# A change to a kernel

A Trainium2 kernel in raw Bass. Each change is traced through the code before it is run; then its result is given, and at the end why.

## The inputs

From the reference program:

~~~python
D_MODEL = 1024
BATCH = 1
SEQ = 256
DEPTH = 2
MEM_TOKENS = 256
GRID_W = 64
A_HEADS = 4
A_HEAD_DIM = D_MODEL // 8
A_WIDTH = A_HEADS * A_HEAD_DIM
A_CONV = 5
A_CHUNK = 128
B_HEADS = 8
B_HEAD_DIM = D_MODEL // 16
B_WIDTH = B_HEADS * B_HEAD_DIM
NA_ROWS = 8
NA_COLS = 16
C_HEADS = 8
C_HEAD_DIM = D_MODEL // 16
C_WIDTH = C_HEADS * 2 * C_HEAD_DIM
Q_BLOCK = 128
X_HEADS = 4
X_HEAD_DIM = D_MODEL // X_HEADS
FFN_HIDDEN = -(-8 * D_MODEL // (3 * 256)) * 256
ROPE_THETA = 10000.0
LN_EPS = 1e-5
DEEPNORM_ALPHA = (2 * DEPTH) ** 0.25
DEEPNORM_BETA = (8 * DEPTH) ** -0.25
N_EVEN = (DEPTH + 1) // 2
N_ODD = DEPTH // 2
EVEN_IN = 4 * A_WIDTH + 4 * A_HEADS + 3 * B_WIDTH
STATE_NEG = -1e30
MEM_LEN = 256
BLOCK_Q = 128
H_A = 8
DH_A = 64
DC_A = 128
H_IDX = 8
DH_IDX = 64
TOPK_MAX = 256
H_SB = 8
DH_SB = 64
C_CONV = 512
CONV_W = 3
W_A = H_A * DH_A
W_SB = H_SB * DH_SB
W_BRANCH = 512
N_BRANCH = 3
H_X = 4
DH_X = 128
D_FF = 2816
N_BUCKETS = 32
MAX_DISTANCE = 128
N_LN = 4
def setup_inputs(seed=0):
    out = dict(first_inputs(seed))
    for name, value in second_inputs(seed + 1).items():
        if name != "x":
            out[name + "_2"] = value
    return out
def setup_inputs(seed=0):
    import zlib
    import numpy as np
    out = dict(_drawn_inputs(seed))
    spreads = {}
    factors = {'even_rpb': 8.0,
     'odd_lambda': 6.864,
     'odd_subln_g': 7.336,
     'b_gate_2': 8.0,
     'kv_norm_g_2': 8.0,
     'rel_bias_2': 8.0}
    for name, (base, spread) in spreads.items():
        noise = np.random.default_rng([zlib.crc32(name.encode()), seed]).standard_normal(out[name].shape)
        drawn = base * np.exp(spread * noise) if base else spread * noise
        out[name] = __import__('jax').numpy.asarray(drawn.astype(out[name].dtype))
    for name, factor in factors.items():
        out[name] = (out[name] * factor).astype(out[name].dtype)
    return out
~~~

## The kernel

This version passes the check below. Parts that the changes do not touch are left out, as marked.

~~~python
from contextlib import ExitStack
import numpy as np
import concourse.bass as bass
from concourse import mybir
F32 = mybir.dt.float32
F32R = mybir.dt.float32r
ALU = mybir.AluOpType
ACT = mybir.ActivationFunctionType
AX = mybir.AxisListType.X
P = 128
D = 1024
KC = D // P
S = 256
TB = S // P
TILE = 2048
RAW, PARTS = 3, 3
FFN = 2816
HC = FFN // P
ALPHA = 4.0 ** 0.25
EPS = 1e-5
NEG = -1e30
LAM_INIT = 0.8 - 0.6 * float(np.exp(-0.3))
TOPK = 64
FOUND = -3e38
BUCKETS = 32
ROWS = {"even_conv_w": 0, "b_gate_2": 40, "conv_w_2": 88, "kv_norm_g_2": 112, "odd_subln_g": 114}
N_ROWS = 115
CONST = {}
CONST_W = 0
# ... lines 30 to 34 left out
def shape_constants():
# ... lines 36 to 40 left out
    qc, kc = (i % 64)[:, None], (np.arange(S) % 64)[None, :]
# ... lines 42 to 54 left out
    c["cos"] = np.tile(np.cos(ang), (4, 1))
    c["sin"] = np.tile(np.sin(ang), (4, 1))
# ... lines 57 to 70 left out
def program(nc, ctx, A, out, LAST=14):
    def sb(name, shape, dt=F32, on=None):
        return (on or ctx).enter_context(nc.sbuf_tensor(name, shape, dt))
    def sem(name):
        return ctx.enter_context(nc.semaphore(name))
    x = sb("x", [P, TB, D])
    z = sb("z", [P, TB, D])
    xh = sb("xh", [P, KC, S], F32R)
    xl = sb("xl", [P, KC, S], F32R)
# ... lines 80 to 90 left out
    gb = sb("gb", [P, 2, D])
# ... lines 92 to 98 left out
    mv = sb("mv", [P, TB, 4])
# ... lines 100 to 182 left out
    rpb_d = nc.dram_tensor("rpb_rows", [64, 8 * 7 * P], F32, kind="Internal").ap()
    bias_d = nc.dram_tensor("bias_rows", [P, 8 * 512], F32, kind="Internal").ap()
    ps = [ctx.enter_context(nc.psum_tensor(f"bank{b}", [P, 512], F32)) for b in range(8)]
# ... lines 186 to 190 left out
    def sig(name):
        if name not in named:
            named[name] = sem(name)
        return named[name]
    weight_tiles = []
    where = {}
# ... lines 197 to 199 left out
    halves = {}
    def result(name):
        b, n, _, _ = where[name]
        return ps[b], b, n
    SUB = []
# ... lines 205 to 210 left out
    STICK_GATES = {6: 0, 8: 1}
    LATENT_GATES = {-1: 2, 1: 3, 2: 4, 4: 5, 5: 6, 7: 7}
    def open_gate(k):
        return gs[:, k // 2 + 4 * (k % 2), :] if k < 8 else prob[:, k % 2, :]
    def ffn_weights(block_no, layer, which):
        if block_no == 1:
            return A["ffn_w_gu"][layer], A["ffn_w_down"][layer]
        return A["ffn_w_in_2"][layer, which], A["ffn_w_out_2"][layer, which]
    def norm_of(j):
        kind, blk, layer, which = SUB[j]
        if blk == 1:
            return A["ln_g"][layer, j % 3], A["ln_b"][layer, j % 3], 1.0
        n = (j - 6) % 4
        return A["ln_g_2"][layer, n], A["ln_b_2"][layer, n], 0.5 if kind == "ffn" else 1.0
    def cross_of(blk, layer):
        if blk == 1:
            return A["mem"][0], A["mem_wq"][layer], A["mem_wkv"][layer], A["mem_wo"][layer], 2
        return A["mem_2"][0], A["xa_wq_2"][layer], A["xa_wkv_2"][layer], A["xa_wo_2"][layer], 1
    def cross_after(j):
        return j + 1 < LAST and SUB[j + 1][0] == "cross"
    half_names, copies, in_banks, mem_start = [], [], [], {}
    def await_halves(eng, n):
        eng.wait_ge(sig("part_high"), n)
        b, _, _, freed = where[half_names[n - 1]] if in_banks[n - 1] else (None,) * 4
        if in_banks[n - 1]:
            eng.wait_ge(bank_free[b], freed)
        else:
            eng.wait_ge(sig("part_low"), copies[n - 1])
    block = ctx.enter_context(nc.Block())
    @block.tensor
    def _(pe):
        owed = [0]
        def mm(o, a, b, start, stop, full=None, transpose=False):
            ins = pe.transpose(o, a, b) if transpose else pe.matmul(o, a, b, start=start, stop=stop)
            if full is not None:
                bank = where[full][0]
                where[full][2] = len(weight_tiles) - 1
                ins.then_inc(bank_full[bank], 1)
            elif owed[0]:
                ins.then_inc(sig("weights_used"), owed[0])
                owed[0] = 0
        def take(name, ring="work", frees=1):
            b = turn[ring] % 4 + (4 if ring == "work" else 0)
            turn[ring] += 1
            if given[b]:
                pe.wait_ge(bank_free[b], given[b])
            given[b] += frees
            uses[b] += 1
            assert name not in where, name
            where[name] = [b, uses[b], 0, given[b]]
            return ps[b]
        def await_read(*names):
            for name in names:
                pe.wait_ge(bank_free[where[name][0]], where[name][3])
        def weights(pieces, nk):
            n = len(weight_tiles)
            w = sum(piece.shape[-1] for piece in pieces)
            weight_tiles.append((pieces, nk, w))
            pe.wait_ge(sig("w_high"), n + 1)
            pe.wait_ge(sig("w_low"), n + 1)
            s = n % PARTS
            return (wh[:, s, 0:nk * w].rearrange("p (k c) -> p k c", k=nk),
                    wl[:, s, 0:nk * w].rearrange("p (k c) -> p k c", k=nk))
        def three(o, ah, al, bh, bl, first, last, full=None):
            mm(o, ah, bl, first, False)
            mm(o, al, bh, False, False)
            mm(o, ah, bh, False, last, full)
        def parts(name, in_bank=True):
            halves[name] = len(halves)
            half_names.append(name)
            copies.append((copies[-1] if copies else 0) + (not in_bank))
            in_banks.append(in_bank)
        def await_parts(n=None):
            await_halves(pe, len(halves) if n is None else n)
        def proj_T(name, pieces, nk, sh, sl, k0=0, ring="work", frees=1):
            h, l = weights(pieces, nk)
            o = take(name, ring, frees)
            for m in range(2):
                for k in range(nk):
                    c = slice(m * P, m * P + P)
                    three(o[:, m * S:m * S + S], h[:, k, c], l[:, k, c], sh[:, k0 + k, :], sl[:, k0 + k, :],
                          k == 0, k == nk - 1, name if m == 1 and k == nk - 1 else None)
            owed[0] += 1
        def proj_N(names, W, c0, width, k_total, sh, sl, ring="work", frees=1, need=None):
            o = [take(name, ring, frees) for name in names]
            per = min(TILE // width, k_total)
            for k0 in range(0, k_total, per):
                nk = min(per, k_total - k0)
                if need:
                    need(k0 + nk)
                h, l = weights([W[k0 * P:(k0 + nk) * P, c0:c0 + width]], nk)
                for t in range(TB):
                    for k in range(nk):
                        tok = slice(t * P, t * P + P)
                        last = k0 + k == k_total - 1
                        three(o[t][:, 0:width], sh[:, k0 + k, tok], sl[:, k0 + k, tok], h[:, k, :], l[:, k, :],
                              k0 + k == 0, last, names[t] if last else None)
                owed[0] += 1
        def to_T(name, src, ring="work"):
            o = take(name, ring)
            for c in range(4):
                mm(o[:, c * P:c * P + P], src[:, c * P:c * P + P], ident[:, :], True, True,
                   name if c == 3 else None, transpose=True)
        def x_to_T(i):
            for t in range(TB):
                if i == 0:
                    pe.wait_ge(sig("x_loaded"), 16)
                for half in range(2):
                    if i:
                        pe.wait_ge(sig("x_ready"), 4 * (i - 1) + 2 * t + half + 1)
                    to_T(("xT", i, t, half), x[:, t, half * 512:half * 512 + 512])
                    parts(("xT", i, t, half))
        def mem_to_T(j):
            mem_no[0] += 1
            pe.wait_ge(sig("mem_loaded"), 16 * mem_no[0])
            for t in range(TB):
                for half in range(2):
                    to_T(("memT", j, t, half), mem_n[:, t, half * 512:half * 512 + 512])
                    parts(("memT", j, t, half))
        def out_proj(j, W, kc, sh, sl, need=None):
            for half in range(2):
                proj_N([("y", j, t, half) for t in range(TB)], W, half * 512, 512, kc, sh, sl, "acc", need=need)
                if half == 0 and cross_after(j):
                    mem_start[j + 1] = len(halves)
                    mem_to_T(j + 1)
            if cross_after(j):
                cross_kv(j + 1)
        def gate_tile(l_, k):
            n, i = divmod(k, 3)
            c0 = 4296 + 1024 * i + n * S
            proj_T(("bgate", l_, n, i), [A["w_mix_in_2"][l_][:, c0:c0 + S]], KC, xh, xl)
        def conv_tile(l_, i):
            what, c0 = (("cc", 3272), ("ch", 3784), ("cb", 2760))[i % 3]
            n = i // 3
            proj_T((what, l_, n), [A["w_mix_in_2"][l_][:, c0 + n * S:c0 + n * S + S]], KC, xh, xl)
            if what == "cb":
                parts(("yc", l_, n), in_bank=False)
        def cross_kv(j):
            _, blk, layer, _ = SUB[j]
            _, _, wkv, _, c = cross_of(blk, layer)
            await_parts()
            for n in range(2 * c):
                proj_T(("xk", j, n), [wkv[:, n * S:n * S + S]], KC, mh, ml)
            for half in range(c):
                proj_N([("xv", j, t, half) for t in range(TB)], wkv, 512 * c + half * 512, 512, KC, mh, ml)
        def transposed_probs(u, src):
            pe.wait_ge(sig("prob_ready"), unit[0] + u + 1)
            name = ("T", unit[0] + u)
            o = take(name)
            for kb in range(TB):
                for t in range(TB):
                    mm(o[:, kb * S + t * P:kb * S + t * P + P], src(t, kb), ident[:, :], True, True,
                       name if kb == 1 and t == 1 else None, transpose=True)
        def cross(j):
            _, blk, layer, _ = SUB[j]
            _, wq, _, wo, c = cross_of(blk, layer)
            await_parts()
            for n in range(2 * c):
                proj_T(("xq", j, n), [wq[:, n * S:n * S + S]], KC, xh, xl)
            await_read(*[(what, j, n) for what in ("xk", "xq") for n in range(2 * c)])
            await_read(*[("xv", j, t, half) for t in range(TB) for half in range(c)])
            for t in range(4 + 2):
# ... lines 373 to 381 left out
                if t >= 2:
# ... lines 383 to 385 left out
                    for i in range(c):
                        for kb in range(TB):
                            mm(o[:, i * S:i * S + S], xv[:, kb, (c * u + i) * P:(c * u + i + 1) * P],
                               probT[:, u % 2, kb * S:kb * S + S], kb == 0, kb == 1,
                               ("O", unit[0] + u) if i == c - 1 and kb == 1 else None)
                    parts(("O", unit[0] + u))
            unit[0] += 4
            await_parts()
            out_proj(j, wo, 4 * c, oh, ol)
        def ffn(j):
            _, blk, layer, which = SUB[j]
            wgu, wdown = ffn_weights(blk, layer, which)
            await_parts()
            base = len(halves)
            for q in range(HC // 2):
                proj_T(("gate", j, q), [wgu[:, q * S:q * S + S]], KC, xh, xl)
                proj_T(("up", j, q), [wgu[:, FFN + q * S:FFN + q * S + S]], KC, xh, xl)
                parts(("hid", j, q), in_bank=False)
            out_proj(j, wdown, HC, hh, hl, need=lambda k: await_parts(base + (k + 1) // 2))
        def even(j):
            W = A["even_w_in"][0]
            await_parts()
            h, l = weights([W[:, 2048:2064]], KC)
            o = take("gates")
            for t in range(TB):
# ... lines 411 to 490 left out
            def score(u):
                r = slice(64 * (u % 2), 64 * (u % 2) + 64)
                o = take(("S", unit[0] + u))
                for tb in range(TB):
                    mm(o[:, tb * S:tb * S + S], bq[r, u // 2, tb * P:tb * P + P], bk[r, u // 2, :], True, True,
                       ("S", unit[0] + u) if tb == 1 else None)
# ... lines 497 to 511 left out
            unit[0] += 8
            await_parts()
            out_proj(j, A["even_w_out"][0], KC, oh, ol)
        def heads_out(name, u, v_of, p_of):
            o = take(name, "acc") if u % 2 == 0 else ps[where[name][0]]
            r = slice(64 * (u % 2), 64 * (u % 2) + 64)
            for kb in range(TB):
                mm(o[r, 0:S], v_of(kb), p_of(kb), kb == 0, kb == 1, name if u % 2 and kb == 1 else None)
            if u % 2:
                parts(name)
        def odd(j):
            W = A["odd_w_in"][0]
            await_parts()
            pe.wait_ge(sig("odd_loaded"), 16)
            for n in range(8 + 1):
                if n < 8:
                    proj_T(("rp", n), [W[:, n * S:n * S + S]], KC, xh, xl)
                if n >= 1:
                    await_read(("rp", n - 1))
                    o = take(("rot", n - 1), "acc")
                    mm(o[:, :], oc[:, 0:P], rs[:, (n - 1) % 2, :], True, True, ("rot", n - 1))
            for half in range(2):
                proj_N([("dv", t, half) for t in range(TB)], W, 2048 + half * 512, 512, KC, xh, xl)
            await_read(*[("dv", t, half) for t in range(TB) for half in range(2)])
            pe.wait_ge(sig("rope_done"), 8)
            for t in range(8 + 2):
                if t < 8:
                    for c in range(2):
                        r = slice(64 * c, 64 * c + 64)
                        o = take(("S", unit[0] + t, c))
                        for tb in range(TB):
                            mm(o[:, tb * S:tb * S + S], rq[r, t, tb * P:tb * P + P], rq[r, 8 + t, :], True, True,
                               ("S", unit[0] + t, c) if tb == 1 else None)
                if 1 <= t <= 8:
                    u = t - 1
                    buf = (prob, logit)[u % 2]
                    transposed_probs(u, lambda tb, kb: buf[:, 0, tb * S + kb * P:tb * S + kb * P + P])
                if t >= 2:
                    u = t - 2
                    await_read(("T", unit[0] + u))
                    o = take(("O", unit[0] + u), "acc")
                    for tb in range(TB):
                        for kb in range(TB):
                            mm(o[:, tb * P:tb * P + P], probT[:, u % 2, kb * S + tb * P:kb * S + tb * P + P],
                               dv[:, kb, u * P:u * P + P], kb == 0, kb == 1,
                               ("O", unit[0] + u) if tb == 1 and kb == 1 else None)
            for u in range(8):
                pe.wait_ge(sig("diff_normed"), u + 1)
                o = take(("OT", u))
                for tb in range(TB):
                    mm(o[:, tb * P:tb * P + P], on[:, u, tb, :], ident[:, :], True, True,
                       ("OT", u) if tb == 1 else None, transpose=True)
                parts(("OT", u), in_bank=False)
            unit[0] += 8
            await_parts()
            out_proj(j, A["odd_w_out"][0], KC, oh, ol)
        def merge(j):
            _, _, l_, _ = SUB[j]
            W = A["w_mix_in_2"][l_]
            await_parts()
            proj_N([("ckv", l_, t) for t in range(TB)], W, 512, P, KC, xh, xl)
            h, l = weights([W[:, 1152:1216], W[:, 1152:1216], W[:, 1216:1224]], KC)
# ... lines 574 to 667 left out
            unit[0] += 8
            await_parts()
            for n in range(4):
                for i in range(3):
# ... lines 672 to 674 left out
                parts(("merged", l_, n), in_bank=False)
            await_parts()
            out_proj(j, A["w_mix_out_2"][l_], KC, oh, ol)
        unit = [0]
        mem_no = [0]
        tri_le, tri_ge = ec[:, 0:P], ec[:, P:2 * P]
        pe.wait_ge(sig("ident_loaded"), 16)
        x_to_T(0)
        pe.wait_ge(sig("rows_loaded"), 16 * 5)
        o = take("cols")
        mm(o[:, 0:N_ROWS], prow[0:N_ROWS, :], ident[0:N_ROWS, 0:N_ROWS], True, True, "cols", transpose=True)
        program_of = {"even": even, "odd": odd, "merge": merge, "cross": cross, "ffn": ffn}
        for j, (kind, _, _, _) in enumerate(SUB[:LAST]):
            program_of[kind](j)
            if j + 1 < LAST:
                x_to_T(j + 1)
    raw_done = []
    for n, (pieces, _, _) in enumerate(weight_tiles):
        raw_done.append(16 * len(pieces) + (raw_done[n - RAW] if n >= RAW else 0))
    def raw_tile(n):
        _, nk, w = weight_tiles[n]
        return raw[:, n % RAW, 0:nk * w]
    @block.scalar
    def _(act):
        tile = [0]
        step = [0]
        high_no = [0]
        unit = [0]
        def split_to(n):
            while tile[0] <= min(n, len(weight_tiles) - 1):
                t = tile[0]
                act.wait_ge(raw_full[t % RAW], raw_done[t])
                if t >= PARTS:
                    act.wait_ge(sig("weights_used"), t - PARTS + 1)
                _, nk, w = weight_tiles[t]
                act.activation(wh[:, t % PARTS, 0:nk * w], raw_tile(t), ACT.Copy).then_inc(sig("w_high"), 1)
                tile[0] += 1
        def ahead(name):
            split_to(where[name][2] + PARTS - 1)
        def get(name):
            b, n, _, _ = where[name]
            ahead(name)
            act.wait_ge(bank_full[b], n)
            return ps[b]
        def await_read(name):
            act.wait_ge(bank_free[where[name][0]], where[name][3])
        def free(name, ins):
            ins.then_inc(bank_free[where[name][0]], 1)
        def link(ins):
            step[0] += 1
            ins.then_inc(sig("act_step"), 1)
            act.wait_ge(sig("act_step"), step[0])
        def high(name, dst, src):
            assert halves[name] == high_no[0], name
            high_no[0] += 1
            act.activation(dst, src, ACT.Copy).then_inc(sig("part_high"), 1)
        def wait(name, n):
            act.wait_ge(sig(name), n)
        def quad(ap):
            return ap.rearrange("p (c s) -> p c s", c=4)
        def two(ap):
            return ap.rearrange("p (c s) -> p c s", c=2)
        def x_to_T(i):
            for t in range(TB):
                for half in range(2):
                    o = get(("xT", i, t, half))
                    high(("xT", i, t, half), xh[:, half * 4:half * 4 + 4, t * P:t * P + P], quad(o[:, :]))
        def norm(j):
            ahead(("y", j, 1, 1))
            for t in range(TB):
                wait("var_ready", 2 * j + t + 1)
                act.activation(mv[:, t, 2:3], mv[:, t, 1:2], ACT.Sqrt).then_inc(sig("std_ready"), 1)
        def out_proj(j):
            if cross_after(j):
                for t in range(TB):
                    for half in range(2):
                        name = ("memT", j + 1, t, half)
                        high(name, mh[:, half * 4:half * 4 + 4, t * P:t * P + P], quad(get(name)[:, :]))
            norm(j)
            if cross_after(j):
                c = cross_of(SUB[j + 1][1], 0)[4]
                for n in range(2 * c):
                    name = ("xk", j + 1, n)
                    o = get(name)
                    free(name, act.activation(xk[:, 2 * n:2 * n + 2, :], two(o[:, :]), ACT.Copy))
        def exps(g, src, dst, k0=0):
            for tb in range(TB):
                ins = act.activation(dst[:, tb * S:tb * S + S], src[:, tb * S:tb * S + S], ACT.Exp,
                                     bias=nmax[:, g % 2, k0 + tb:k0 + tb + 1],
                                     accum_out=psum_e[:, g % 2, k0 + tb:k0 + tb + 1])
            return ins
        def probs_T(g):
            name = ("T", g)
            o = get(name)
            free(name, act.activation(probT[:, g % 2, :], o[:, :], ACT.Copy))
        def softmax(n_units, biased, after=None):
# ... lines 771 to 788 left out
            unit[0] += n_units
        def cross(j):
            c = cross_of(SUB[j][1], 0)[4]
            for n in range(2 * c):
# ... lines 793 to 798 left out
            def after(u):
                name = ("O", base + u)
                o = get(name)
                high(name, oh[:, c * u:c * u + c, :], o[:, 0:c * S].rearrange("p (c s) -> p c s", c=c))
            softmax(4, False, after)
            out_proj(j)
        def ffn(j):
            for q in range(HC // 2 + 1):
                if q < HC // 2:
                    o = get(("gate", j, q))
                    free(("gate", j, q), act.activation(gate_s[:, q % 2, :], o[:, :], ACT.Silu))
                if q >= 1:
                    ahead(("up", j, q - 1))
                    await_read(("up", j, q - 1))
                    high(("hid", j, q - 1), hh[:, 2 * q - 2:2 * q, :], two(hid[:, (q - 1) % 2, :]))
            out_proj(j)
# ... lines 815 to 867 left out
            def after(u):
                if u % 2:
                    name = ("O", base + u - 1)
                    o = get(name)
                    high(name, oh[:, 4 + u // 2, :], o[:, 0:S])
            softmax(8, True, after)
            out_proj(j)
        def odd(j):
            wait("lam_sums", 1)
            act.activation(lam[:, 2:4], lam[:, 0:2], ACT.Exp).then_inc(sig("lam_exp"), 1)
            for n in range(8):
                o = get(("rp", n))
                if n >= 2:
                    wait("rope_done", n - 1)
                free(("rp", n), act.activation(rs[:, n % 2, :], o[:, :], ACT.Copy,
                                                            scale=0.125 if n < 4 else 1.0))
            for t in range(8 + 1):
                if t < 8:
                    g = unit[0] + t
                    for c in range(2):
                        src = get(("S", g, c))
                        wait("neg_max", g + 1)
                        free(("S", g, c), exps(g, src, (prob, logit)[t % 2][:, c, :], k0=2 * c))
                if t >= 1:
                    probs_T(unit[0] + t - 1)
            wait("diff_var", 1)
            act.activation(oss[:, 1, :], oss[:, 0, :], ACT.Sqrt).then_inc(sig("diff_std"), 1)
            for u in range(8):
                await_read(("OT", u))
                high(("OT", u), oh[:, u, :], osq[:, u % 2, :])
            unit[0] += 8
            out_proj(j)
        def gate_tile(l_, k):
            n, i = divmod(k, 3)
            name = ("bgate", l_, n, i)
            o = get(name)
            if k >= 10:
                await_read(("branch", l_, (k - 2) // 3, (k - 2) % 3))
            for m in range(2):
                r = ROWS["b_gate_2"] + (l_ * 3 + i) * 8 + 2 * n + m
                ins = act.activation(open_gate(k)[:, m * S:m * S + S], o[:, m * S:m * S + S], ACT.Sigmoid,
                                     bias=pc[:, r:r + 1])
            free(name, ins)
        def conv_tile(l_, i):
            n = i // 3
            if i % 3 == 0:
                o = get(("cc", l_, n))
                if n:
                    wait("part_low", copies[halves[("yc", l_, 0)]])
                free(("cc", l_, n), act.activation(bm[:, 1, :], o[:, :], ACT.Copy))
            elif i % 3 == 2:
                get(("cb", l_, n))
                await_read(("cb", l_, n))
                high(("yc", l_, n), yh[:, 8 + 2 * n:10 + 2 * n, :], two(bm[:, 1, :]))
        def merge(j):
# ... lines 923 to 988 left out
            for n in range(4):
                for i in range(3):
                    if 3 * n + i >= 8:
                        gate_tile(l_, 3 * n + i)
                ahead(("branch", l_, n, 2))
                wait("merged_ready", 4 * l_ + n + 1)
                high(("merged", l_, n), oh[:, 2 * n:2 * n + 2, :], two(logit[:, n % 2, :]))
            out_proj(j)
        split_to(1)
        x_to_T(0)
        program_of = {"even": even, "odd": odd, "merge": merge, "cross": cross, "ffn": ffn}
        for j, (kind, _, _, _) in enumerate(SUB[:LAST]):
            program_of[kind](j)
            if j + 1 < LAST:
                x_to_T(j + 1)
    @block.vector
    def _(dve):
        tile = [0]
        step = [0]
        low_no = [0]
        unit = [0]
        biased_no = [0]
        def split_to(n):
            while tile[0] <= min(n, len(weight_tiles) - 1):
                t = tile[0]
                dve.wait_ge(raw_full[t % RAW], raw_done[t])
                dve.wait_ge(sig("w_high"), t + 1)
                if t >= PARTS:
                    dve.wait_ge(sig("weights_used"), t - PARTS + 1)
                _, nk, w = weight_tiles[t]
                dve.tensor_tensor(wl[:, t % PARTS, 0:nk * w], raw_tile(t),
                                  wh[:, t % PARTS, 0:nk * w].bitcast(F32), ALU.subtract)\
                   .then_inc(sig("w_low"), 1)
                tile[0] += 1
        def ahead(name):
            split_to(where[name][2] + PARTS - 1)
        def get(name):
            b, n, _, _ = where[name]
            ahead(name)
            dve.wait_ge(bank_full[b], n)
            return ps[b]
        def free(name, ins):
            ins.then_inc(bank_free[where[name][0]], 1)
        def await_read(name):
            dve.wait_ge(bank_free[where[name][0]], where[name][3])
        def wait(name, n):
            dve.wait_ge(sig(name), n)
        def link(ins):
            step[0] += 1
            ins.then_inc(sig("dve_step"), 1)
            dve.wait_ge(sig("dve_step"), step[0])
        def low(name, dst, src, hi, from_bank=True):
            assert halves[name] == low_no[0], name
            low_no[0] += 1
            wait("part_high", low_no[0])
            assert in_banks[low_no[0] - 1] == from_bank, name
            ins = dve.tensor_tensor(dst, src, hi.bitcast(F32), ALU.subtract)
            if from_bank:
                free(name, ins)
            else:
                ins.then_inc(sig("part_low"), 1)
        def copy_used(name):
            wait("part_low", copies[halves[name]])
        def quad(ap):
            return ap.rearrange("p (c s) -> p c s", c=4)
        def two(ap):
            return ap.rearrange("p (c s) -> p c s", c=2)
        def along(v, n):
            return v.unsqueeze(2).broadcast_to([P, v.shape[1], n])
        def x_to_T(i):
            for t in range(TB):
                for half in range(2):
                    name = ("xT", i, t, half)
                    o = get(name)
                    c = slice(half * 4, half * 4 + 4)
                    low(name, xl[:, c, t * P:t * P + P], quad(o[:, :]), xh[:, c, t * P:t * P + P])
        def out_proj(j):
            _, _, c = norm_of(j)
            def residual(t, half):
                f = slice(half * 512, half * 512 + 512)
                name = ("y", j, t, half)
                o = get(name)
                free(name, dve.scalar_tensor_tensor(z[:, t, f], x[:, t, f], ALPHA / c, o[:, :], ALU.mult, ALU.add))
                await_read(name)
                link(dve.bn_stats(stat[:, t, half, :], z[:, t, f]))
            for t in range(TB):
                residual(t, 0)
            if cross_after(j):
                for t in range(TB):
                    for h2 in range(2):
                        name = ("memT", j + 1, t, h2)
                        o = get(name)
                        k = slice(h2 * 4, h2 * 4 + 4)
                        low(name, ml[:, k, t * P:t * P + P], quad(o[:, :]), mh[:, k, t * P:t * P + P])
            ahead(("y", j, 1, 1))
            for t in range(TB):
                residual(t, 1)
                link(dve.bn_aggr(mv[:, t, 0:2], stat[:, t, 0:2, :]))
                dve.tensor_scalar(mv[:, t, 1:2], mv[:, t, 1:2], EPS / c ** 2, None, ALU.add)\
                   .then_inc(sig("var_ready"), 1)
                if t == 0:
                    wait("gains_loaded", 32 * (j + 1))
                link(dve.scalar_tensor_tensor(z[:, t, :], z[:, t, :], mv[:, t, 0:1], gb[:, 0, :],
                                              ALU.subtract, ALU.mult))
                wait("std_ready", 2 * j + t + 1)
                link(dve.reciprocal(mv[:, t, 3:4], mv[:, t, 2:3]))
                for half in range(2):
                    f = slice(half * 512, half * 512 + 512)
                    dve.scalar_tensor_tensor(x[:, t, f], z[:, t, f], mv[:, t, 3:4], gb[:, 1, f],
                                             ALU.mult, ALU.add).then_inc(sig("x_ready"), 1)
            if cross_after(j):
                c = cross_of(SUB[j + 1][1], 0)[4]
                for half in range(c):
                    for t in range(TB):
                        name = ("xv", j + 1, t, half)
                        o = get(name)
                        free(name, dve.tensor_copy(xv[:, t, half * 512:half * 512 + 512], o[:, :]))
        def softmax(n_units, biased, after=None):
            for t in range(n_units + 2):
                if t < n_units:
                    neg_max(unit[0] + t, biased)
                if 1 <= t <= n_units:
                    normalise(unit[0] + t - 1, biased)
                if t >= 2 and after:
                    after(t - 2)
            unit[0] += n_units
        def neg_max(g, biased):
            o = get(("S", g))
            if biased:
                dve.wait_ge(sig("bias_ready"), biased_no[0] + 1)
                if g >= 2:
                    wait("neg_max", g - 1)
                free(("S", g), dve.tensor_tensor(logit[:, g % 2, :], o[:, :], bm[:, g % 2, :], ALU.add))
                await_read(("S", g))
                o = logit[:, g % 2, :]
                biased_no[0] += 1
            dve.tensor_reduce(nmax[:, g % 2, 0:2], two(o[:, :] if not biased else o), AX, ALU.max, negate=True)\
               .then_inc(sig("neg_max"), 1)
        def normalise(g, biased):
            if biased:
                wait("exp_done", biased_done[0] + 1)
                biased_done[0] += 1
            else:
                await_read(("S", g))
            link(dve.reciprocal(rden[:, g % 2, 0:2], psum_e[:, g % 2, 0:2]))
            dve.tensor_tensor(two(prob[:, g % 2, :]), two(prob[:, g % 2, :]), along(rden[:, g % 2, 0:2], S),
                              ALU.mult).then_inc(sig("prob_ready"), 1)
        def cross(j):
            c = cross_of(SUB[j][1], 0)[4]
            base = unit[0]
            def after(u):
                name = ("O", base + u)
                o = get(name)
                k = slice(c * u, c * u + c)
                low(name, ol[:, k, :], o[:, 0:c * S].rearrange("p (c s) -> p c s", c=c), oh[:, k, :])
            split_to(where[("S", base)][2] + PARTS - 1)
            softmax(4, False, after)
            out_proj(j)
        def ffn(j):
            for q in range(HC // 2 + 1):
                if q < HC // 2:
                    name = ("up", j, q)
                    o = get(name)
                    await_read(("gate", j, q))
                    if q >= 2:
                        copy_used(("hid", j, q - 2))
                    free(name, dve.tensor_tensor(hid[:, q % 2, :], gate_s[:, q % 2, :], o[:, :], ALU.mult))
                if q >= 1:
                    k = slice(2 * q - 2, 2 * q)
                    low(("hid", j, q - 1), hl[:, k, :], two(hid[:, (q - 1) % 2, :]), hh[:, k, :], False)
            out_proj(j)
# ... lines 1160 to 1282 left out
            def after(u):
                if u % 2:
                    name = ("O", base + u - 1)
                    o = get(name)
                    low(name, ol[:, 4 + u // 2, :], o[:, 0:S], oh[:, 4 + u // 2, :])
# ... lines 1288 to 1433 left out
            def choose(tb):
                w = P * (tb + 1)
                for r in range(TOPK // 8):
                    link(dve.max(top8[:, :], score[:, tb, 0:w]))
                    link(dve.match_replace(score[:, tb, 0:w], top8[:, :], score[:, tb, 0:w], FOUND))
                link(dve.tensor_scalar(selm[:, tb, :], score[:, tb, :], FOUND / 3, NEG, ALU.is_ge, ALU.mult))
                dve.tensor_tensor(selm[:, tb, :], selm[:, tb, :], sc_[:, tb * S:tb * S + S], ALU.add)\
                   .then_inc(sig("chosen"), 1)
# ... lines 1442 to 1514 left out
        split_to(0)
        x_to_T(0)
        o = get("cols")
        free("cols", dve.tensor_copy(pc[:, 0:N_ROWS], o[:, 0:N_ROWS]))
        await_read("cols")
        program_of = {"even": even, "odd": odd, "merge": merge, "cross": cross, "ffn": ffn}
        for j, (kind, _, _, _) in enumerate(SUB[:LAST]):
            program_of[kind](j)
            if j + 1 < LAST:
                x_to_T(j + 1)
    @block.gpsimd
    def _(pool):
        step = [0]
        unit = [0]
        biased = [0]
        mems = [0]
        def await_read(name):
            pool.wait_ge(bank_free[where[name][0]], where[name][3])
        def link(ins):
            step[0] += 1
            ins.then_inc(sig("pool_step"), 1)
            pool.wait_ge(sig("pool_step"), step[0])
        def const(dst, name, width, what):
            c0 = CONST[name][0]
            pool.dma_start(dst, A["consts"][:, c0:c0 + width]).then_inc(sig(what), 16)
        def gains(j):
            if j:
                pool.wait_ge(sig("x_ready"), 4 * j)
            g, b, _ = norm_of(j)
            for i, v in enumerate((g, b)):
                pool.dma_start(gb[:, i, :], v.partition_broadcast(P)).then_inc(sig("gains_loaded"), 16)
        def mem_load(j):
            if not cross_after(j) or j >= LAST:
                return
            await_halves(pool, mem_start[j + 1])
            pool.dma_start(mem_n[:, :, :], cross_of(SUB[j + 1][1], 0)[0].rearrange("(t p) d -> p t d", p=P))\
                .then_inc(sig("mem_loaded"), 16)
        def cross(j):
            unit[0] += 4
        def ffn(j):
            pass
        def even(j):
            def load(u):
                for r in range(4):
                    src = bass.AP(tensor=rpb_d.tensor, offset=(u * 7 + 3 - r) * P + 63,
                                  ap=[[7 * 8 * P - 1, 64], [P, 4], [1, 64]])
                    q = slice(64 * (r % 2), 64 * (r % 2) + 64)
                    c0 = (r // 2) * S
                    pool.dma_start(bm[q, u % 2, c0:c0 + S].rearrange("p (a c) -> p a c", a=4), src)\
                        .then_inc(sig(f"bias_loaded{u % 2}"), 16)
            def mask(u):
                pool.wait_ge(sig(f"bias_loaded{u % 2}"), 64 * (u // 2 + 1))
                m = ec[:, 256:512].unsqueeze(1).broadcast_to([P, 2, S])
                b = bm[:, u % 2, :].rearrange("p (t s) -> p t s", t=2)
                pool.tensor_tensor(b, b, m, ALU.add).then_inc(sig("bias_ready"), 1)
# ... lines 1570 to 1595 left out
        def odd(j):
            const(oc[:, :], "rot", 640, "odd_loaded")
            pool.dma_start(lamt[:, :, :].rearrange("p a e -> p (a e)"),
                           A["odd_lambda"][0].rearrange("a e -> (a e)").partition_broadcast(P))\
                .then_inc(sig("lam_loaded"), 16)
            unit[0] += 8
        def merge(j):
# ... lines 1603 to 1610 left out
            def load(u):
                src = bass.AP(tensor=bias_d.tensor, offset=u * 512 + 127, ap=[[8 * 512 - 1, P], [1, 384]])
                pool.dma_start(gth[:, u % 2, :], src).then_inc(sig(f"distance_loaded{u % 2}"), 16)
# ... lines 1614 to 1620 left out
            pool.wait_ge(sig("chosen"), 2 * (l_ + 1))
            pool.wait_ge(sig("part_low"), copies[halves[("yc", l_, 1)]])
            for u in range(8):
                if u >= 2:
# ... lines 1625 to 1652 left out
    def _(sp):
        c0 = CONST["ident"][0]
        sp.dma_start(ident[:, :], A["consts"][:, c0:c0 + P]).then_inc(sig("ident_loaded"), 16)
        sp.dma_start(x[:, :, :], A["x"][0].rearrange("(t p) d -> p t d", p=P)).then_inc(sig("x_loaded"), 16)
        for t, (pieces, nk, w) in enumerate(weight_tiles):
            if t >= RAW:
                sp.wait_ge(sig("w_high"), t - RAW + 1)
                sp.wait_ge(sig("w_low"), t - RAW + 1)
            dst = raw_tile(t).rearrange("p (k c) -> p k c", k=nk)
            c0 = 0
            for piece in pieces:
                c1 = c0 + piece.shape[-1]
                sp.dma_start(dst[:, :, c0:c1], piece.rearrange("(k p) c -> p k c", p=P))\
                  .then_inc(raw_full[t % RAW], 16)
                c0 = c1
        sp.wait_ge(sig("x_ready"), 4 * LAST)
        sp.dma_start(out[0].rearrange("(t p) d -> p t d", p=P), x[:, :, :]).then_inc(out_stored, 16)
        sp.wait_ge(out_stored, 16)
def kernel(**inputs):
# ... lines 1672 to 1675 left out
    for name, value in [*inputs.items(), ("consts", shape_constants())]:
        a = np.ascontiguousarray(value)
        arrays[f"in_{name}"] = a
        args[name] = nc.dram_tensor(f"in_{name}", a.shape, mybir.dt.from_np(a.dtype), kind="ExternalInput").ap()
    out = nc.dram_tensor("out_0", (1, S, D), F32, kind="ExternalOutput").ap()
# ... lines 1681 to 1685 left out
~~~

## The check

Each version is built for the chip and then run in the instruction-level simulator with its race detector on. The run must end, and the outputs must be finite and agree with the reference within bounds. A version can fail by a data race, a semaphore race, a deadlock, NaN or inf, wrong values, a read of memory that it has not written, or a refusal by the build. The simulator fills memory that was never written with NaN and refuses most reads of bytes that still belong to an earlier tile.

## Change 1, to the kernel above

~~~diff
--- before.py
+++ after.py
@@ -240,14 +240,16 @@
     @block.tensor
     def _(pe):
         owed = [0]
+        counted = [0]
         def mm(o, a, b, start, stop, full=None, transpose=False):
             ins = pe.transpose(o, a, b) if transpose else pe.matmul(o, a, b, start=start, stop=stop)
             if full is not None:
                 bank = where[full][0]
-                where[full][2] = len(weight_tiles) - 1
+                where[full][2] = min(len(weight_tiles) - 1, counted[0])
                 ins.then_inc(bank_full[bank], 1)
             elif owed[0]:
                 ins.then_inc(sig("weights_used"), owed[0])
+                counted[0] += owed[0]
                 owed[0] = 0
         def take(name, ring="work", frees=1):
             b = turn[ring] % 4 + (4 if ring == "work" else 0)
@@ -282,11 +284,13 @@
             in_banks.append(in_bank)
         def await_parts(n=None):
             await_halves(pe, len(halves) if n is None else n)
-        def proj_T(name, pieces, nk, sh, sl, k0=0, ring="work", frees=1):
+        def proj_T(name, pieces, nk, sh, sl, k0=0, ring="work", frees=1, entry=False):
             h, l = weights(pieces, nk)
             o = take(name, ring, frees)
             for m in range(2):
                 for k in range(nk):
+                    if entry and m == 0 and k % 4 == 0:
+                        await_parts(len(halves) - 1 + k // 4)
                     c = slice(m * P, m * P + P)
                     three(o[:, m * S:m * S + S], h[:, k, c], l[:, k, c], sh[:, k0 + k, :], sl[:, k0 + k, :],
                           k == 0, k == nk - 1, name if m == 1 and k == nk - 1 else None)
@@ -311,8 +315,8 @@
             for c in range(4):
                 mm(o[:, c * P:c * P + P], src[:, c * P:c * P + P], ident[:, :], True, True,
                    name if c == 3 else None, transpose=True)
-        def x_to_T(i):
-            for t in range(TB):
+        def x_to_T(i, blocks=range(TB)):
+            for t in blocks:
                 if i == 0:
                     pe.wait_ge(sig("x_loaded"), 16)
                 for half in range(2):
@@ -327,14 +331,50 @@
                 for half in range(2):
                     to_T(("memT", j, t, half), mem_n[:, t, half * 512:half * 512 + 512])
                     parts(("memT", j, t, half))
-        def out_proj(j, W, kc, sh, sl, need=None):
-            for half in range(2):
-                proj_N([("y", j, t, half) for t in range(TB)], W, half * 512, 512, kc, sh, sl, "acc", need=need)
-                if half == 0 and cross_after(j):
+        def y_tile(j, W, half, k0, kc):
+            if k0 == 0:
+                for t in range(TB):
+                    take(("y", j, t, half), "acc")
+            return weights([W[k0 * P:min(k0 + 4, kc) * P, half * 512:half * 512 + 512]], min(4, kc - k0))
+        def y_products(j, t, half, k0, kc, sh, sl, tile):
+            h, l = tile
+            name = ("y", j, t, half)
+            o = ps[where[name][0]]
+            for k in range(k0, min(k0 + 4, kc)):
+                tok = slice(t * P, t * P + P)
+                three(o[:, :], sh[:, k, tok], sl[:, k, tok], h[:, k - k0, :], l[:, k - k0, :], k == 0, k == kc - 1,
+                      name if k == kc - 1 else None)
+        def y_step(j, W, half, k0, kc, sh, sl):
+            tile = y_tile(j, W, half, k0, kc)
+            for t in range(TB):
+                y_products(j, t, half, k0, kc, sh, sl, tile)
+            owed[0] += 1
+        def out_proj(j, W, kc, sh, sl, need=None, steps=None):
+            if steps is None:
+                steps = [(half, k0) for half in range(2) for k0 in range(0, kc, 4)]
+            held = 0 if cross_after(j) else 3 if kc > KC else 2
+            for half, k0 in steps[:len(steps) - held]:
+                if need:
+                    need(min(k0 + 4, kc))
+                y_step(j, W, half, k0, kc, sh, sl)
+                if half == 0 and k0 + 4 >= kc and cross_after(j):
                     mem_start[j + 1] = len(halves)
                     mem_to_T(j + 1)
+            tiles = []
+            for half, k0 in steps[len(steps) - held:]:
+                if need:
+                    need(min(k0 + 4, kc))
+                tiles.append(y_tile(j, W, half, k0, kc))
+                y_products(j, 0, half, k0, kc, sh, sl, tiles[-1])
+            for i, (half, k0) in enumerate(steps[len(steps) - held:]):
+                if i == held - 1 and j + 1 < LAST:
+                    x_to_T(j + 1, [0])
+                y_products(j, 1, half, k0, kc, sh, sl, tiles[i])
+                owed[0] += 1
             if cross_after(j):
                 cross_kv(j + 1)
+            elif j + 1 < LAST:
+                x_to_T(j + 1, [1])
         def gate_tile(l_, k):
             n, i = divmod(k, 3)
             c0 = 4296 + 1024 * i + n * S
@@ -352,6 +392,8 @@
             for n in range(2 * c):
                 proj_T(("xk", j, n), [wkv[:, n * S:n * S + S]], KC, mh, ml)
             for half in range(c):
+                if half == c - 1:
+                    x_to_T(j)
                 proj_N([("xv", j, t, half) for t in range(TB)], wkv, 512 * c + half * 512, 512, KC, mh, ml)
         def transposed_probs(u, src):
             pe.wait_ge(sig("prob_ready"), unit[0] + u + 1)
@@ -395,10 +437,9 @@
         def ffn(j):
             _, blk, layer, which = SUB[j]
             wgu, wdown = ffn_weights(blk, layer, which)
-            await_parts()
             base = len(halves)
             for q in range(HC // 2):
-                proj_T(("gate", j, q), [wgu[:, q * S:q * S + S]], KC, xh, xl)
+                proj_T(("gate", j, q), [wgu[:, q * S:q * S + S]], KC, xh, xl, entry=q == 0)
                 proj_T(("up", j, q), [wgu[:, FFN + q * S:FFN + q * S + S]], KC, xh, xl)
                 parts(("hid", j, q), in_bank=False)
             out_proj(j, wdown, HC, hh, hl, need=lambda k: await_parts(base + (k + 1) // 2))
@@ -521,11 +562,10 @@
                 parts(name)
         def odd(j):
             W = A["odd_w_in"][0]
-            await_parts()
             pe.wait_ge(sig("odd_loaded"), 16)
             for n in range(8 + 1):
                 if n < 8:
-                    proj_T(("rp", n), [W[:, n * S:n * S + S]], KC, xh, xl)
+                    proj_T(("rp", n), [W[:, n * S:n * S + S]], KC, xh, xl, entry=n == 0)
                 if n >= 1:
                     await_read(("rp", n - 1))
                     o = take(("rot", n - 1), "acc")
@@ -686,8 +726,6 @@
         program_of = {"even": even, "odd": odd, "merge": merge, "cross": cross, "ffn": ffn}
         for j, (kind, _, _, _) in enumerate(SUB[:LAST]):
             program_of[kind](j)
-            if j + 1 < LAST:
-                x_to_T(j + 1)
     raw_done = []
     for n, (pieces, _, _) in enumerate(weight_tiles):
         raw_done.append(16 * len(pieces) + (raw_done[n - RAW] if n >= RAW else 0))
@@ -734,16 +772,18 @@
             return ap.rearrange("p (c s) -> p c s", c=4)
         def two(ap):
             return ap.rearrange("p (c s) -> p c s", c=2)
-        def x_to_T(i):
-            for t in range(TB):
+        def x_to_T(i, blocks=range(TB)):
+            for t in blocks:
                 for half in range(2):
                     o = get(("xT", i, t, half))
                     high(("xT", i, t, half), xh[:, half * 4:half * 4 + 4, t * P:t * P + P], quad(o[:, :]))
         def norm(j):
-            ahead(("y", j, 1, 1))
-            for t in range(TB):
+            for t in range(TB):
+                ahead(("y", j, 1 if cross_after(j) else t, 1))
                 wait("var_ready", 2 * j + t + 1)
                 act.activation(mv[:, t, 2:3], mv[:, t, 1:2], ACT.Sqrt).then_inc(sig("std_ready"), 1)
+                if j + 1 < LAST and not cross_after(j):
+                    x_to_T(j + 1, [t])
         def out_proj(j):
             if cross_after(j):
                 for t in range(TB):
@@ -757,6 +797,7 @@
                     name = ("xk", j + 1, n)
                     o = get(name)
                     free(name, act.activation(xk[:, 2 * n:2 * n + 2, :], two(o[:, :]), ACT.Copy))
+                x_to_T(j + 1)
         def exps(g, src, dst, k0=0):
             for tb in range(TB):
                 ins = act.activation(dst[:, tb * S:tb * S + S], src[:, tb * S:tb * S + S], ACT.Exp,
@@ -999,8 +1040,6 @@
         program_of = {"even": even, "odd": odd, "merge": merge, "cross": cross, "ffn": ffn}
         for j, (kind, _, _, _) in enumerate(SUB[:LAST]):
             program_of[kind](j)
-            if j + 1 < LAST:
-                x_to_T(j + 1)
     @block.vector
     def _(dve):
         tile = [0]
@@ -1055,8 +1094,8 @@
             return ap.rearrange("p (c s) -> p c s", c=2)
         def along(v, n):
             return v.unsqueeze(2).broadcast_to([P, v.shape[1], n])
-        def x_to_T(i):
-            for t in range(TB):
+        def x_to_T(i, blocks=range(TB)):
+            for t in blocks:
                 for half in range(2):
                     name = ("xT", i, t, half)
                     o = get(name)
@@ -1071,8 +1110,10 @@
                 free(name, dve.scalar_tensor_tensor(z[:, t, f], x[:, t, f], ALPHA / c, o[:, :], ALU.mult, ALU.add))
                 await_read(name)
                 link(dve.bn_stats(stat[:, t, half, :], z[:, t, f]))
-            for t in range(TB):
-                residual(t, 0)
+            by_block = SUB[j][0] == "cross"
+            if not by_block:
+                for t in range(TB):
+                    residual(t, 0)
             if cross_after(j):
                 for t in range(TB):
                     for h2 in range(2):
@@ -1080,25 +1121,32 @@
                         o = get(name)
                         k = slice(h2 * 4, h2 * 4 + 4)
                         low(name, ml[:, k, t * P:t * P + P], quad(o[:, :]), mh[:, k, t * P:t * P + P])
-            ahead(("y", j, 1, 1))
-            for t in range(TB):
+            for t in range(TB):
+                ahead(("y", j, 1 if cross_after(j) else t, 1))
+                if by_block:
+                    residual(t, 0)
                 residual(t, 1)
                 link(dve.bn_aggr(mv[:, t, 0:2], stat[:, t, 0:2, :]))
                 dve.tensor_scalar(mv[:, t, 1:2], mv[:, t, 1:2], EPS / c ** 2, None, ALU.add)\
                    .then_inc(sig("var_ready"), 1)
                 if t == 0:
                     wait("gains_loaded", 32 * (j + 1))
-                link(dve.scalar_tensor_tensor(z[:, t, :], z[:, t, :], mv[:, t, 0:1], gb[:, 0, :],
-                                              ALU.subtract, ALU.mult))
-                wait("std_ready", 2 * j + t + 1)
-                link(dve.reciprocal(mv[:, t, 3:4], mv[:, t, 2:3]))
                 for half in range(2):
                     f = slice(half * 512, half * 512 + 512)
+                    link(dve.scalar_tensor_tensor(z[:, t, f], z[:, t, f], mv[:, t, 0:1], gb[:, 0, f],
+                                                  ALU.subtract, ALU.mult))
+                    if half == 0:
+                        wait("std_ready", 2 * j + t + 1)
+                        link(dve.reciprocal(mv[:, t, 3:4], mv[:, t, 2:3]))
                     dve.scalar_tensor_tensor(x[:, t, f], z[:, t, f], mv[:, t, 3:4], gb[:, 1, f],
                                              ALU.mult, ALU.add).then_inc(sig("x_ready"), 1)
+                if j + 1 < LAST and not cross_after(j):
+                    x_to_T(j + 1, [t])
             if cross_after(j):
                 c = cross_of(SUB[j + 1][1], 0)[4]
                 for half in range(c):
+                    if half == c - 1:
+                        x_to_T(j + 1)
                     for t in range(TB):
                         name = ("xv", j + 1, t, half)
                         o = get(name)
@@ -1520,8 +1568,6 @@
         program_of = {"even": even, "odd": odd, "merge": merge, "cross": cross, "ffn": ffn}
         for j, (kind, _, _, _) in enumerate(SUB[:LAST]):
             program_of[kind](j)
-            if j + 1 < LAST:
-                x_to_T(j + 1)
     @block.gpsimd
     def _(pool):
         step = [0]
~~~

### Trace

1. The hunks, in order.
- `mm`: a new tally `counted`; a name's tile index becomes `min(len(weight_tiles) - 1, counted[0])`, which steers `split_to` on the scalar and vector queues.
- `proj_T`: `entry` waits per half of xh/xl. It replaces the opening `await_parts()` of `ffn` and `odd`.
- `x_to_T` takes `blocks` on three engines.
- `out_proj` on the tensor queue: `y_tile`, `y_products`, `y_step`; the last 2 or 3 tiles are held, block 0 first, then block 1, with `x_to_T(j+1,[0])` before the final block-1 products. Touches wh/wl slots, acc banks 0-3, work banks 4-7.
- `cross_kv`: `x_to_T(j)` before the last xv half.
- Scalar: `norm` interleaves `x_to_T`; after xk with a cross next.
- Vector: `by_block`, per-half z update, interleaved `x_to_T`.
- The three main loops lose `x_to_T(j + 1)`.

2. Do the held tiles fit three slots? For ffn, kc=22 gives k0 = 0,4,...,20, so 6 tiles per half. If half 0 ends at tile m, half 1 uses m+1..m+6 and m+4..m+6 are held. Splitting t needs `weights_used` t-2; for m+6 that is m+4. After `y_step` of m+3, `owed` is 1, and the first non-full product on m+4 raises it to m+4, before `weights` asks for m+6. Slots m+4, m+5, m+6 differ mod 3. Width 4*512=2048 fits `TILE`. It closes.

3. Does `ahead` block on a release that comes too late? y(j,0,1) fills with len-1 = m+6 and counted = m+4, so `split_to(m+6)` needs exactly `weights_used` m+4, already due. The old index would have asked for m+8, whose split needs m+6, which only comes after x is ready; `min` prevents that cycle. The following xT names: block 1 on m+4 and m+5 is done and the first transpose pays the second owed unit, counted = m+6, so `split_to(m+8)` needs m+6, which that transpose supplies. Scalar `norm` issues the Sqrt before asking for xT, so x_ready does not wait on it. y(j,1,1): index m+6 again. The next sublayer's first tile m+7 is therefore already split.

4. Could `min` lower an index elsewhere and leave a tile unsplit? In ordinary tiles the first product of tile n pays n-1's unit, so counted = n = len-1; `rot`, one full matmul, pays nothing but still sees counted = n. Left-out places in `even` and `merge` cannot be checked; no printed line leaves units unpaid across a tile.

5. kc=4 (cross in block 2): steps (0,0),(1,0), both held. Then y(j,1,0) fills only after block 0. The vector queue would hang if it called `residual(1,0)` first; `by_block = SUB[j][0] == "cross"` makes it take (0,0),(0,1), then x. Index: n0 for y(j,0,0), min(n0+1,n0)=n0 for y(j,0,1), so splits reach n0+2. For kc=8 and 22 the held tiles lie in half 1 only, so y(j,1,0) is full before the vector's two first residuals. All four y names have distinct acc banks.

6. Is there a cycle among the three engines at block 0? Tensor waits x_ready 4j+1; vector adds it after residual(0,*), var_ready, std_ready; scalar gives std_ready after `ahead(y,j,0,1)` and var_ready. Then transposes fill, scalar writes xh, vector writes xl, vector frees. The fourth transposes take work banks freed earlier. Tensor then finishes y(j,1,1), vector does `residual(1,1)`. x_ready counts 4j+1..4j+4 arrive in order t, half, as the waits expect. No cycle.

7. Cross next: held = 0, so `steps[:len(steps)]` runs all and the later loops are empty. c=2 with y's last tile n: xk are n+1..n+4, xv half 0 n+5,n+6, xT, xv half 1 n+7,n+8. Scalar reaches n+6 from xk3 and n+8 from xT; vector reaches n+8 from xv(0,0). Work banks: xk a,b,c,d; xv a,b; xT c,d,a,b; xv c,d. The xT on a needs xv(j,0,0) freed, which vector does before its `x_to_T`, since that sits at half==c-1. c=1: xk a,b; xT c,d,a,b; a needs xk0, freed by scalar before `x_to_T`. Closed.

8. Part order: `high`/`low` assert the index. Tensor: memT, xT with a cross next; xT block 0, block 1 otherwise; no other `parts` between. Scalar and vector follow the same order.

9. `entry`: halves are xT (0,0),(0,1),(1,0),(1,1). At k=0 `len-1` covers both half-0 writes, chunks 0-3; at k=4 `len` covers chunks 4-7. m=1 comes later on the same queue. In `ffn` and `odd` nothing is appended after the xT parts beforehand. The hid counts are unchanged: `base + (22+1)//2` = base+11.

10. Overwrites: does an early xh write hit a reader? Scalar waits the xT bank's fill. The Trainium skill's PSUM page states that matmuls start and complete in program order, so all earlier xh products are finished. out_proj reads oh or hh.

11. The vector's per-half update: mv[:,t,0:1] is linked after `bn_aggr`; each z half is linked before its x write; the reciprocal is linked before the first x. The skill's VectorE page warns that a same-engine read after write can be stale when no semaphore stands between two consecutive ops; `link` supplies one each time.

12. Last sublayer: `j + 1 < LAST` fails on all three engines, so no xT is taken; block 1 still runs for every held tile and x_ready reaches 4*LAST.

13. The riskiest access is the early `split_to` against held tiles, closed by `min(len(weight_tiles) - 1, counted[0])`; next is block 0's transposes before y(j,1,*) ends, closed by `by_block`. No printed line fails; the forecast is a pass, with the left-out parts of `even` and `merge` as the remaining doubt.

Verdict before the run: it passes the check (chance of passing: 84 in 100).

### Result

The version passed the check.

## Why change 1 passed

A near version deadlocked:

~~~text
DeadlockException: Deadlock detected!
simulate(): machine quiescent with 13 timeline(s) still parked — deadlock:
  Core 0: ACT waits for PE, PE waits for DVE, DVE waits for ACT.
  Core 0: ACT is stuck at I-17955 (Activation, kernel.py:748): weights_used (Sem126) is 33 and must be >= 34. PE I-1864 (Matmult, kernel.py:245) would add 1, but comes 1 instruction after I-1863, where PE is stuck; 344 more instructions would add to it.
  Core 0: PE is stuck at I-1863 (EventSemaphore, just before kernel.py:245): x_ready (Sem138) is 4 and must be >= 5. DVE I-20747 (TensorScalarPtr, kernel.py:1141) would add 1, but comes 12 instructions after I-20726, where DVE is stuck; 51 m
~~~

From that version to this one:

~~~diff
--- before.py
+++ after.py
@@ -779,6 +779,6 @@
                     high(("xT", i, t, half), xh[:, half * 4:half * 4 + 4, t * P:t * P + P], quad(o[:, :]))
         def norm(j):
-            ahead(("y", j, 1, 1))
-            for t in range(TB):
+            for t in range(TB):
+                ahead(("y", j, 1 if cross_after(j) else t, 1))
                 wait("var_ready", 2 * j + t + 1)
                 act.activation(mv[:, t, 2:3], mv[:, t, 1:2], ACT.Sqrt).then_inc(sig("std_ready"), 1)
@@ -1122,6 +1122,6 @@
                         k = slice(h2 * 4, h2 * 4 + 4)
                         low(name, ml[:, k, t * P:t * P + P], quad(o[:, :]), mh[:, k, t * P:t * P + P])
-            ahead(("y", j, 1, 1))
-            for t in range(TB):
+            for t in range(TB):
+                ahead(("y", j, 1 if cross_after(j) else t, 1))
                 if by_block:
                     residual(t, 0)
~~~

The riskiest place is how far the scalar and vector queues split weights before block 0 is normalised. With L the last held tile, y(j,1,1) is filled after the block-0 transposes, at index L. `ahead` on it splits to L+2, which needs `weights_used` L, and the first of those transposes pays that unit behind an `x_ready` wait.

The near version called `ahead(("y", j, 1, 1))` before its block loops on both queues. Its message fits L = 34: ACT wants 34 and has 33; PE holds the missing unit one instruction past its wait for `x_ready` 5, which is 4j+1 with j = 1. DVE waits for ACT, likely on `w_high` for that same tile; the message does not name that semaphore.

This version asks `ahead(("y", j, 1 if cross_after(j) else t, 1))`. For t = 0, y(j,0,1) carries `min(len(weight_tiles) - 1, counted[0])`, which is the first held tile. With two held tiles that is L-1, with three L-2, and its split needs only units of tiles before the held ones. So the square root and x do not wait on the transposes. When a cross follows, nothing is held and index 1 is safe. The deciding rule is in the code: a queue must not wait for a count whose increment depends on its own later work.

On a chip. No chip run of this version is shown, and a pass in the simulator leaves that open.

The trace in hindsight. The forecast was right. Step 3 decided it with the counts m+4 and m+6, and step 6 named the scalar queue's `ahead(y,j,0,1)` ahead of std_ready.

Step 5 is false: "The vector queue would hang if it called `residual(1,0)` first". With kc=4, trip i=0 of the held loop fills y(j,1,0); `x_to_T` runs only at i = held-1 = 1. Its index n0 asks for a split needing `weights_used` n0, already paid. No x_ready wait stands before it.

Step 13 repeats this: "closed by `by_block`". That flag closes no cycle here; the per-block `ahead`, together with `min`, does. Step 13's first credit, to `min` alone, is incomplete: the diff from the near version leaves that line as it was, and the near version deadlocked.

Step 4 left `even` and `merge` open; in the simulator, the pass settles that doubt.

To carry over. When a change puts the next stage's transposes inside a matmul stage's held tiles, check for each look-ahead split which instruction pays the count it needs, and whether that instruction waits on the splitting queue's own later output.
